# A change to a kernel

A Trainium2 kernel in Tile. Each change is traced through the code before it is run; then its result is given, and at the end why.

## The inputs

From the reference program:

~~~python
D_MODEL = 1024
BATCH = 1
SEQ = 256
DEPTH = 1
HGRN_EXPAND = 128
HGRN_WIDTH = D_MODEL
HGRN_HEADS = HGRN_WIDTH // HGRN_EXPAND
HGRN_HEAD_V = HGRN_WIDTH // HGRN_HEADS
HGRN_CHUNK = 16
POOL_WINDOWS = (2, 4, 8, 16)
POOL_GROUPS = len(POOL_WINDOWS)
POOL_WIDTH = D_MODEL
POOL_GROUP_DIM = POOL_WIDTH // POOL_GROUPS
D_FF = 4 * D_MODEL
IN_COLS = 4 * HGRN_WIDTH + POOL_WIDTH + 2 * D_MODEL
DEEPNORM_ALPHA = (2.0 * DEPTH) ** 0.25
DEEPNORM_BETA = (8.0 * DEPTH) ** -0.25
LN_EPS = 1e-5
RMS_EPS = 1e-6
N_MEM = 256
EPS = 1e-6
NEG = -1e30
ROPE_THETA = 10000.0
MOBA_HEADS = 8
MOBA_HD = 64
MOBA_WIDTH = MOBA_HEADS * MOBA_HD
MOBA_BLOCK = 256
MOBA_TOPK = 3
Q_CHUNK = 128
GMLP_GROUPS = 8
GMLP_GD = 64
GMLP_WIDTH = GMLP_GROUPS * GMLP_GD
GMLP_CHUNK = 128
N_BRANCH = 2
IN_COLS_2 = 3 * MOBA_WIDTH + 2 * GMLP_WIDTH + N_BRANCH * D_MODEL
XA_HEADS = 4
XA_HD = 128
XA_WIDTH = XA_HEADS * XA_HD
PEER_HEADS = 8
PEER_NKEYS = 128
PEER_N = PEER_NKEYS * PEER_NKEYS
PEER_DQ = 256
def setup_inputs(seed=0):
    out = dict(first_inputs(seed))
    for name, value in second_inputs(seed + 1).items():
        if name != "x":
            out[name + "_2"] = value
    return out
def setup_inputs(seed=0):
    import zlib
    import numpy as np
    out = dict(_drawn_inputs(seed))
    spreads = {}
    factors = {'lb_logits': 3.216,
     'hgrn_norm_g': 3.805,
     'norm_mix_g_2': 4.353,
     'gmlp_norm_g_2': 6.915,
     'norm_xa_g_2': 8.0,
     'norm_mem_g_2': 8.0,
     'norm_ffn_g_2': 27.84,
     'final_g_2': 31.91}
    for name, (base, spread) in spreads.items():
        noise = np.random.default_rng([zlib.crc32(name.encode()), seed]).standard_normal(out[name].shape)
        drawn = base * np.exp(spread * noise) if base else spread * noise
        out[name] = __import__('jax').numpy.asarray(drawn.astype(out[name].dtype))
    for name, factor in factors.items():
        out[name] = (out[name] * factor).astype(out[name].dtype)
    return out
~~~

## The kernel

This version passes the check below. Parts that the changes do not touch are left out, as marked.

~~~python
import math
import concourse.bass as bass
import concourse.tile as tile
from concourse import mybir
from concourse._compat import with_exitstack
from contextlib import ExitStack
F32 = mybir.dt.float32
F32R = mybir.dt.float32r
I32 = mybir.dt.int32
U32 = mybir.dt.uint32
AF = mybir.ActivationFunctionType
OP = mybir.AluOpType
AX = mybir.AxisListType
P = 128
T = 256
D = 1024
ALPHA = 2.0 ** 0.25
# ... lines 18 to 23 left out
def kernel_body(ctx: ExitStack, tc: tile.TileContext, A: dict, out: bass.AP, dbg=None):
    nc = tc.nc
    V, S, G, PE = nc.vector, nc.scalar, nc.gpsimd, nc.tensor
    const = ctx.enter_context(tc.tile_pool(name="const", bufs=1))
    keep = ctx.enter_context(tc.tile_pool(name="keep", bufs=1))
    raw_p = ctx.enter_context(tc.tile_pool(name="raw", bufs=3))
    sm = ctx.enter_context(tc.tile_pool(name="sm", bufs=2))
    ps_n = ctx.enter_context(tc.tile_pool(name="ps_n", bufs=4, space=bass.MemoryType.PSUM))
# ... lines 32 to 37 stand in the diff
        return big.tile(list(shape), dt, tag="b", name=name)
    def t2(name, shape=(P, 512), dt=F32):
        return sm.tile(list(shape), dt, tag="t2", name=name, bufs=8)
    def bank(pool, name, shape=(P, 512)):
        return pool.tile(list(shape), F32, tag="k", name=name)
    def bn(name):
        return bank(ps_n, name)
    def bp(name, shape=(P, 2, T)):
        return bank(ps_p, name, shape)
    def bs(name, shape=(P, 4, P)):
        return bank(ps_s, name, shape)
    def f32(ap):
        return ap.bitcast(F32)
    def tok(t):
        return slice(t * P, t * P + P)
    ALL = slice(0, T)
    sides = []
    def side(gen, rate=1.0):
# ... lines 56 to 62 stand in the diff
                s[2] -= 1.0
                if next(s[0], None) is None:
                    sides.remove(s)
                    break
    def finish(*which):
        for s in which:
            if s in sides:
                for _ in s[0]:
                    pass
                sides.remove(s)
    def stream(src, n, first=2048):
        c = 0
        while c < n:
            w = min(first if c == 0 else 2048, n - c)
            raw = raw_p.tile([P, 2048], F32, tag="raw", name="raw")
            nc.sync.dma_start(raw[:, :w], src[:, c:c + w])
            for o in range(0, w, 1024):
                pc = spl_p.tile([P, 2, 1024], F32R, tag="w", name="w")
                S.activation(pc[:, 0, :], raw[:, o:o + 1024], AF.Copy)
# ... lines 82 to 88 stand in the diff
        def parts():
            r = []
            for k in range(nk):
                if cur[1] == 1024:
                    cur[0], cur[1] = next(st), 0
                r.append((cur[0], cur[1]))
                cur[1] += P
            return r
        def block(o, b, pp, ts):
            for k in range(nk):
                (hi, lo), f = pp[k]
                PE.matmul(o, hi[:, f:f + P], xh(b, k, ts), start=(k == 0), stop=False)
                PE.matmul(o, hi[:, f:f + P], xl(b, k, ts), start=False, stop=False)
                PE.matmul(o, lo[:, f:f + P], xh(b, k, ts), start=False, stop=(k == nk - 1))
# ... lines 103 to 108 stand in the diff
                    if b % 2:
                        pump()
                evac(0, 4, ps, tok(t))
        for b0 in range(4 if head else 0, nblk, 2):
            ps = bp("pt")
            for j in range(2):
                block(ps[:, j, :], b0 + j, parts(), ALL)
                if cur[1] == 1024:
                    pump()
            evac(b0, 2, ps, ALL)
# ... lines 119 to 125 stand in the diff
        ps = [[bn("pn") for _ in range(nh)] for _ in range(2)]
        st = stream(src, nk * n)
        def part(t, pc, k0):
            hi, lo = pc
            for kk in range(pks):
                k = k0 + kk
                for i, (xx, ww) in enumerate(((xh, hi), (xl, hi), (xh, lo))):
                    for h in range(nh):
                        PE.matmul(ps[t][h], xx(k, t), ww[:, kk * n + h * 512:kk * n + h * 512 + 512],
                                  start=(k == 0 and i == 0), stop=(k == nk - 1 and i == 2))
        npc = nk // pks
        held = []
        for i in range(npc):
            pc = next(st)
            if i < npc - tail:
                for t in range(2):
                    part(t, pc, i * pks)
                pump()
# ... lines 144 to 149 stand in the diff
                    pump()
            evac(t, ps[t])
    def xt_of(pair):
        hi, lo = pair
        return (lambda k, t: hi[:, k, tok(t)]), (lambda k, t: lo[:, k, tok(t)])
    def split_to(hi, lo, src):
        S.activation(hi, src, AF.Copy)
        V.tensor_tensor(lo, src, f32(hi), OP.subtract)
    def sigmoid(dst, src):
        S.activation(dst, src, AF.Tanh, scale=0.5)
        V.tensor_scalar(dst, dst, 0.5, 0.5, op0=OP.mult, op1=OP.add)
    def xpair(name):
        return (keep.tile([P, 8, T], F32R, tag="xh", name=name + "h"),
                keep.tile([P, 8, T], F32R, tag="xl", name=name + "l"))
# ... lines 164 to 166 left out
    xs = xpair("x")
    for h in range(4):
        k2 = slice(h * 2, h * 2 + 2)
        nc.scalar.dma_start(xT[:, k2, :], A["xT"][:, k2, :])
    for h in range(4):
        k2 = slice(h * 2, h * 2 + 2)
        split_to(xs[0][:, k2, :], xs[1][:, k2, :], xT[:, k2, :])
    ident = const.tile([P, P], F32, name="ident")
    G.memset(ident, 1.0)
    G.affine_select(ident, ident, pattern=[[1, P]], compare_op=OP.is_equal, fill=0.0, base=0, channel_multiplier=-1)
    hg, psc, g_mix, g_xa, g_mem, g_ffn = (pvec[:, i, :] for i in range(2, 8))
    epsb = const.tile([P, 1], F32, name="epsb")
    G.memset(epsb, RMS_EPS)
    iof = const.tile([P, P], F32, name="iof")
    G.iota(iof, pattern=[[1, P]], base=0, channel_multiplier=0, allow_small_or_imprecise_dtypes=True)
    def rsqrt(src, mul, eps):
        v = sm.tile([P, 1], F32, tag="rs_v", name="rs_v")
        s = sm.tile([P, 1], I32, tag="rs_s", name="rs_s")
        y = sm.tile([P, 1], F32, tag="rs_y", name="rs_y")
        a = sm.tile([P, 1], F32, tag="rs_a", name="rs_a")
# ... lines 187 to 209 stand in the diff
            jk = t2("jk")
            S.activation(jk, z[:, i * 512:i * 512 + 512], AF.Square, accum_out=ss[:, i:i + 1])
        if w > 512:
            V.tensor_tensor(ss[:, 0:1], ss[:, 0:1], ss[:, 1:2], OP.add)
        return rsqrt(ss[:, 0:1], 1.0 / w, RMS_EPS)
    def to_t(half, t, pair, gv=None):
        hi, lo = pair
        for q in range(2):
            src = half(q)
            ps = bs("tr")
            for k in range(4):
                PE.transpose(ps[:, k, :], src[:, k * P:(k + 1) * P], ident)
            k4 = slice(q * 4, q * 4 + 4)
            if gv is None:
                fr = ps
            else:
# ... lines 226 to 238 stand in the diff
    le = const.tile([P, 2, 8], F32, name="le")
    V.tensor_tensor(lmx, pvec[:, 0, :], pvec[:, 1, :], OP.max)
    for i in range(2):
        V.tensor_tensor(le[:, i, :], pvec[:, i, :], lmx, OP.subtract)
    S.activation(le, le, AF.Exp)
    V.tensor_tensor(lmx, le[:, 0, :], le[:, 1, :], OP.add)
    V.reciprocal(lmx, lmx)
    V.tensor_tensor(lb, le[:, 0, :], lmx, OP.mult)
    V.tensor_scalar(oml, lb, -0.5, 0.5, op0=OP.mult, op1=OP.add)
    V.tensor_tensor(lb, lb, oml, OP.add)
    def h4(name):
        x = big.tile([P, 2, 4, T], F32, tag="b", name=name)
        return x[:, 0], x[:, 1]
    msk = {}
    def masks():
        for nm in ("d", 16, 32):
            m = big.tile([P, P], I32, name=f"mask{nm}", bufs=1)
            if nm == "d":
                G.memset(m, 1)
                G.affine_select(m, m, pattern=[[1, P]], compare_op=OP.is_ge, fill=0.0, base=0, channel_multiplier=-1)
                G.affine_select(m, m, pattern=[[-16, 8], [0, 16]], compare_op=OP.is_ge, fill=0.0, base=0,
                                channel_multiplier=1)
            else:
                G.memset(m, 0)
                for s in range(0, P, 2 * nm):
                    G.memset(m[s:s + nm, s + nm:s + 2 * nm], 1)
            msk[nm] = m
    masks()
    scm = big.tile([P, 4, T], F32, name="scm", bufs=1)
    G.memset(scm, 1.0)
    G.memset(scm.rearrange("p h (c s) -> p (h c) s", s=16)[:, :, 0:1], 0.0)
    onesm = big.tile([P, P], F32, name="onesm", bufs=1)
    G.memset(onesm, 1.0 / P)
# ... lines 272 to 276 left out
    cm = big.tile([P, P], F32, name="cm", bufs=1)
    G.memset(cm, 0.0)
    G.affine_select(cm, cm, pattern=[[-1, P]], compare_op=OP.is_ge, fill=NEG, base=0, channel_multiplier=1)
    hst = [None, None]
    def proj_fq(u):
        h0 = u * 4
# ... lines 283 to 299 left out
    def hgrn(u):
        h0 = u * 4
# ... lines 302 to 313 left out
        S.activation(eng, gc, AF.Exp, scale=-1.0)
# ... lines 315 to 350 left out
        for nm, kk, qq in (("d", eng, qd[16]), (16, kd[16], qd[16]), (32, kd[32], qd[32])):
# ... lines 352 to 366 left out
        ps = bs("hs")
        for h in range(4):
            PE.matmul(ps[:, h, :], x128[:, h, 0:P], x128[:, h, P:T], start=True, stop=True)
        S.activation(sx, ps, AF.Copy)
        yield 1
        for t in range(2):
            ps = bs("ho")
            for h in range(4):
                c = slice((h0 + h) * P, (h0 + h + 1) * P)
                PE.matmul(ps[:, h, :], val[:, t, c], sc[t][:, h, :], start=True, stop=(t == 0))
                if t:
                    PE.matmul(ps[:, h, :], val[:, 0, c], sx[:, h, :], start=False, stop=True)
            sq = t2("sq", (P, 4, P))
            S.activation(sq, ps, AF.Square)
            V.tensor_copy(oT[:, h0:h0 + 4, tok(t)], ps)
            yield 1
            ps = bs("hm")
            PE.matmul(ps, onesm, sq, start=True, stop=True)
            S.activation(rr[:, h0:h0 + 4, tok(t)], ps, AF.Ln, bias=epsb)
            yield 1
    def hgrn_end():
        S.activation(rr, rr, AF.Exp, scale=-0.5)
        for h in range(8):
            V.scalar_tensor_tensor(oT[:, h, :], oT[:, h, :], hg[:, h:h + 1], rr[:, h, :], op0=OP.mult, op1=OP.mult)
            if h % 4 == 3:
                yield 1
        for h in range(0, 8, 2):
            c = slice(h, h + 2)
            V.tensor_tensor(oT[:, c, :], oT[:, c, :], sgo[:, c, :], OP.mult)
            split_to(os_[0][:, c, :], os_[1][:, c, :], oT[:, c, :])
            yield 1
    def evac_v(t, ps):
        for h in range(2):
            S.activation(val[:, t, h * 512:h * 512 + 512], ps[h], AF.Copy)
    proj_fq(0)
    proj_fq(1)
# ... lines 403 to 409 stand in the diff
        g = b // 2
        src = pv
        for i in range(g + 1):
            n = 1 << i
            dst = t2("pw", (P, 2, T))
            G.tensor_copy(dst[:, :, :n], src[:, :, :n])
            G.tensor_tensor(dst[:, :, n:], src[:, :, n:], src[:, :, :T - n], OP.add)
            src = dst
        pl = t2("pl", (P, 2, T))
        V.tensor_tensor(pl[:, :, :16], src[:, :, :16], rc[:, g:g + 1, :].to_broadcast([P, 2, 16]), OP.mult)
        V.tensor_scalar(pl[:, :, 16:], src[:, :, 16:], 1.0 / WINDOWS[g], None, op0=OP.mult)
        V.tensor_tensor(pl, pl, pv, OP.subtract)
        split_to(pls[0][:, b:b + 2, :], pls[1][:, b:b + 2, :], pl)
    def evac_p(b, n, ps, ts):
        pv = t2("pv", (P, 2, T))
# ... lines 425 to 433 stand in the diff
            sigmoid(dst[:, b:b + n, ts], ps)
# ... lines 435 to 440 stand in the diff
    def evac_b(b, n, ps, ts):
        for j in range(2):
            V.scalar_tensor_tensor(sgb[:, b + j, :], ps[:, j, :], psc[:, b + j:b + j + 1], sgb[:, b + j, :],
                                   op0=OP.mult, op1=OP.mult)
    gemm_t(A["w_pool"], 8, 2, ((lambda b, k, ts: pls[0][:, (b // 2) * 2 + k, ts]),
                               (lambda b, k, ts: pls[1][:, (b // 2) * 2 + k, ts])), evac_b)
    finish(sde)
    sga = b8("sga")
    gemm_t(A["w_ga"], 8, 8, xk_of(xs), evac_sig(sga))
    ms_ = (b8("mh", dt=F32R), b8("ml", dt=F32R))
    def evac_a(b, n, ps, ts):
        m = t2("mg", (P, 2, T))
        V.tensor_tensor(m, ps, sga[:, b:b + 2, :], OP.mult)
        V.tensor_tensor(m, m, sgb[:, b:b + 2, :], OP.add)
        split_to(ms_[0][:, b:b + 2, :], ms_[1][:, b:b + 2, :], m)
    gemm_t(A["w_a"], 8, 8, xk_of(os_), evac_a)
    xn = b8("xn", (P, 2, D))
    nc.gpsimd.dma_start(xn, A["xn"])
    gb1 = b8("gb1", (P, 2, D))
    for i, nm in enumerate(("ln1_g", "ln1_b")):
        nc.gpsimd.dma_start(gb1[:, i, :], A[nm].to_broadcast([P, D]))
# ... lines 462 to 472 stand in the diff
        r = t2("r", (P, n, 512 // n))
        S.activation(r, ps, AF.Relu)
# ... lines 475 to 491 stand in the diff
            (lambda k, t: hs[k // 8][1][:, k % 8, tok(t)])), evac_down, tail=4)
    if dbg:
        dbg("x2", x2)
    rope = b8("rope", (P, 2, 2, 32))
    nc.gpsimd.dma_start(rope, A["rope"])
    qk = [b8(f"qk{i}", (P, 4, T)) for i in range(2)]
    def evac_qk(i):
        def f(t, ps):
            p4 = ps[0].rearrange("p (h two d) -> p h two d", two=2, d=32)
            cs = rope[:, t, 0, None, None, :].to_broadcast([P, 8, 2, 32])
            sn = rope[:, t, 1, None, :].to_broadcast([P, 8, 32])
            a = t2("ra", (P, 8, 2, 32))
            b = t2("rb", (P, 8, 2, 32))
            V.tensor_tensor(a, p4, cs, OP.mult)
            V.tensor_tensor(b[:, :, 0, :], p4[:, :, 1, :], sn, OP.mult)
            V.tensor_tensor(b[:, :, 1, :], p4[:, :, 0, :], sn, OP.mult)
# ... lines 508 to 520 stand in the diff
    gemm_n(A["w2_v"], 8, 512, xt_of(h2s), evac_av)
    def softmax(e, n, m, scale):
        mx = sm.tile([P, n], F32, tag=f"mx{n}", name="mx")
        V.tensor_reduce(mx, e, AX.X, OP.max)
        V.tensor_tensor(e, e, mx[:, :, None].to_broadcast([P, n, m]), OP.subtract)
        S.activation(e, e, AF.Exp, scale=scale)
        V.tensor_reduce(mx, e, AX.X, OP.add)
        V.reciprocal(mx, mx)
# ... lines 529 to 569 stand in the diff
        S.activation(ug[:, b:b + n, ts], ps, AF.Gelu_apprx_tanh)
    gng = b8("gng", (P, 512))
    nc.gpsimd.dma_start(gng, A["gmlp_g"].to_broadcast([P, 512]))
    wsT = b8("wsT", (P, 12, P))
    bsb = wsT[:, 8:12, :]
    wsT = wsT[:, 0:8, :]
    nc.gpsimd.dma_start(wsT, A["w_s"])
    G.affine_select(wsT, wsT, pattern=[[0, 8], [1, P]], compare_op=OP.is_ge, fill=0.0, base=0, channel_multiplier=-1)
    for s in range(2):
        nc.gpsimd.dma_start(bsb[s * 64:s * 64 + 64], A["b_s"][s:s + 1].to_broadcast([64, 4, P]))
    gvn = b8("gvn", (P, 2, 512))
    def evac_gv(t, ps):
        g = gvn[:, t, :]
        S.activation(g, ps[0], AF.Gelu_apprx_tanh)
        r = rms_scale(g, 512)
        V.scalar_tensor_tensor(g, g, r, gng, op0=OP.mult, op1=OP.mult)
    gemm_n(A["w2_gv"], 8, 512, xt_of(h2s), evac_gv)
    gemm_t(A["w2_u"], 4, 8, xk_of(h2s), evac_u)
    zs = (b8("zh", (P, 4, T), F32R), b8("zl", (P, 4, T), F32R))
    def gating():
        for t in range(2):
            ps = bs("gz")
            for g in range(8):
                PE.matmul(ps[(g % 2) * 64:(g % 2) * 64 + 64, g // 2, :], gvn[:, t, g * 64:g * 64 + 64], wsT[:, g, :],
                          start=True, stop=True)
            z = t2("z", (P, 4, P))
            V.tensor_tensor(z, ps, bsb, OP.add)
            V.tensor_tensor(z, z, ug[:, :, tok(t)], OP.mult)
            split_to(zs[0][:, :, tok(t)], zs[1][:, :, tok(t)], z)
            yield 1
    sdg = side(gating(), 0.3)
    sda = side(attend(), 0.8)
    sga2 = b8("sga2")
    sgb2 = b8("sgb2")
    gemm_t(A["w2_ga"], 8, 8, xk_of(h2s), evac_sig(sga2))
# ... lines 605 to 610 stand in the diff
    finish(sda)
    def evac_ya(b, n, ps, ts):
        m = t2("mg", (P, 2, T))
        V.tensor_tensor(m, ps, sga2[:, b:b + 2, :], OP.mult)
        V.tensor_tensor(m, m, sgb2[:, b:b + 2, :], OP.add)
        split_to(m2s[0][:, b:b + 2, :], m2s[1][:, b:b + 2, :], m)
    gemm_t(A["moba_w"], 8, 4, xk_of(oas), evac_ya)
    h3s = xpair("h3")
    def residual(pair, gv):
        def f(t, ps):
            for h in range(2):
                c = slice(h * 512, h * 512 + 512)
# ... lines 623 to 639 stand in the diff
        dbg("x3", x2)
# ... lines 641 to 647 stand in the diff
        e = b8("e", (P, 4, T))
        for j in range(0, 4, 2):
            ps = bs("xs", (P, 2, T))
            for u in range(2):
                PE.matmul(ps[:, u, :], xq[:, j + u, tok(t)], mk[:, j + u, :], start=True, stop=True)
            S.activation(e[:, j:j + 2, :], ps, AF.Copy)
        softmax(e, 4, T, P ** -0.5)
        es.append(e)
    gemm_n(A["xa_v"], 8, 512, xt_of(mTs), evac_mv)
    for t in range(2):
        e = es[t]
        pts = []
        for s in range(2):
            ps = bs("tr")
            for h in range(4):
                PE.transpose(ps[:, h, :], e[:, h, tok(s)], ident)
            pt = t2("pt", (P, 4, P))
            S.activation(pt, ps, AF.Copy)
            pts.append(pt)
        ps = bs("xo")
        for h in range(4):
            for s in range(2):
                PE.matmul(ps[:, h, :], mvv[:, s, h * P:h * P + P], pts[s][:, h, :], start=(s == 0), stop=(s == 1))
        split_to(oxs[0][:, :, tok(t)], oxs[1][:, :, tok(t)], ps)
    h4s = xpair("h4")
    gemm_n(A["xa_o"], 4, 1024, xt_of(oxs), residual(h4s, g_ffn), tail=4)
    if dbg:
        dbg("x4", x2)
    phase.close()
    big = ctx.enter_context(tc.tile_pool(name="act", bufs=13))
    spl_p = ctx.enter_context(tc.tile_pool(name="spl2", bufs=3))
    skT = b8("skT", (P, 16, P))
    nc.gpsimd.dma_start(skT, A["subkeys"])
    sco = [b8(f"sco{t}", (P, 16, P)) for t in range(2)]
# ... lines 682 to 688 left out
    I1, I2, GH, GL = (rt[:, i, :] for i in range(4))
    done = [0]
    def routing():
        tmp = []
        for t in range(2):
# ... lines 694 to 697 left out
            cs = ra[:, 512:1152].rearrange("p (h a b) -> p h a b", a=10, b=8)
# ... lines 699 to 705 left out
        for hp in range(16):
# ... lines 707 to 711 left out
        for t in range(2):
            va, ixf, cs, tv, gf, rf, c9, js, ii, ix, tp, gr, re = tmp[t]
# ... lines 714 to 721 left out
            for h in range(8):
                top16(tv[:, h, :], tp[:, h, :], cs[:, h, :, :].rearrange("p a b -> p (a b)"))
                yield 1
# ... lines 725 to 728 left out
            V.scalar_tensor_tensor(c9, gf, 9.0, rf, op0=OP.is_equal, op1=OP.mult)
            V.tensor_scalar(js[:, 0], gf, -1.0, 0.0, op0=OP.add, op1=OP.max)
            V.tensor_tensor(js[:, 0], js[:, 0], c9, OP.add)
            V.tensor_tensor(js[:, 1], rf, c9, OP.subtract)
            V.tensor_scalar(gf, gf, 1.0, 8.0, op0=OP.is_equal, op1=OP.mult)
            V.tensor_tensor(js[:, 1], js[:, 1], gf, OP.add)
            yield 1
            V.tensor_tensor(rf, tv, tv[:, :, 0:1].to_broadcast([P, 8, 16]), OP.subtract)
            S.activation(tv, rf, AF.Exp)
            sm8 = sm.tile([P, 8], F32, tag="sm8", name="sm8")
            V.tensor_reduce(sm8, tv, AX.X, OP.add)
            V.reciprocal(sm8, sm8)
            V.tensor_tensor(ii[:, 2], tv, sm8[:, :, None].to_broadcast([P, 8, 16]), OP.mult)
            yield 1
            for w in range(2):
                eq = b8("eq", (P, 8, 16, 16))
                for q in range(2):
                    hh = slice(q * 4, q * 4 + 4)
                    V.tensor_tensor(eq[:, hh].rearrange("p h k j -> p (h k) j"),
                                    js[:, w, hh].rearrange("p h k -> p (h k)")[:, :, None].to_broadcast([P, 64, 16]),
                                    iof[:, None, 0:16].to_broadcast([P, 64, 16]), OP.is_equal)
                    yield 1
                for h in range(8):
                    V.tensor_tensor(eq[:, h], eq[:, h], ixf[:, h, w, None, :].to_broadcast([P, 16, 16]), OP.mult)
                    if h % 4 == 3:
                        yield 1
                for q in range(2):
# ... lines 756 to 761 stand in the diff
            V.tensor_copy(rt[:, 0:2, tok(t)], ps[:, 0:2, :])
            gh = sm.tile([P, P], F32R, tag="gh", name="gh", bufs=1)
            S.activation(gh, ps[:, 2, :], AF.Copy)
            V.tensor_copy(GH[:, tok(t)], f32(gh))
            V.tensor_tensor(GL[:, tok(t)], ps[:, 2, :], GH[:, tok(t)], OP.subtract)
            yield 1
# ... lines 768 to 785 stand in the diff
        def evac(b, n, ps, ts):
            S.activation(act[g][:, b:b + n, :], ps, AF.Gelu_apprx_tanh)
# ... lines 788 to 813 stand in the diff
        st = stream(A["peer_up"][:, g * 8192:(g + 1) * 8192], 8192)
        for i0 in range(0, 8, 2):
            wh = t2("wh", (P, 2, T), F32R)
            wl = t2("wl", (P, 2, T), F32R)
            src = act[g][:, i0:i0 + 2, :]
            split_to(wh, wl, src)
            for j in range(2):
                hi, lo = next(st)
                beg = first and i0 == 0 and j == 0
                end = last and i0 == 6 and j == 1
                for t in range(2):
                    for n, (x, w) in enumerate(((wh, hi), (wl, hi), (wh, lo))):
                        for h in range(2):
                            PE.matmul(yps[t][h], x[:, j, tok(t)], w[:, h * 512:h * 512 + 512], start=(beg and n == 0),
# ... lines 828 to 831 left out
    finish(sdr)
    sr = side(route(0, 4), 0.6)
    for g in range(6, 13):
        down(g)
    finish(sr)
# ... lines 837 to 839 left out
    sr = side(route(4, 6), 0.6)
# ... lines 841 to 844 left out
    finish(sr)
# ... lines 846 to 860 left out
def _layout(inputs):
# ... lines 862 to 869 left out
    def tok(x):
        return np.ascontiguousarray(x.reshape(2, P, D).transpose(1, 0, 2))
# ... lines 872 to 881 left out
    for nm in ("ln1_g", "ln1_b", "ln2_g", "ln2_b"):
# ... lines 883 to 886 left out
    for i, nm in enumerate(("w_q", "w_f", "w_i", "w_o", "w_p", "w_ga", "w_gb")):
# ... lines 888 to 894 left out
    for i, nm in enumerate(("w2_q", "w2_k", "w2_v", "w2_u", "w2_gv")):
        r[nm] = (tl if nm == "w2_u" else nat)(w[:, i * 512:(i + 1) * 512])
    for i, nm in enumerate(("w2_ga", "w2_gb")):
# ... lines 898 to 933 left out
~~~

## The check

Each version is built for the chip and then run in the instruction-level simulator with its race detector on. The run must end, and the outputs must be finite and agree with the reference within bounds. A version can fail by a data race, a semaphore race, a deadlock, NaN or inf, wrong values, a read of memory that it has not written, or a refusal by the build. The simulator fills memory that was never written with NaN and refuses most reads of bytes that still belong to an earlier tile. Tile gives a tile its slot at its first write; tiles of one tag take their slots in the order in which the code first writes them, while other ready work may be reordered; a deadlock over slots is found when the kernel is built.

## Change 1, to the kernel above

~~~diff
--- before.py
+++ after.py
@@ -32,6 +32,7 @@
     ps_p = ctx.enter_context(tc.tile_pool(name="ps_p", bufs=2, space=bass.MemoryType.PSUM))
     ps_s = ctx.enter_context(tc.tile_pool(name="ps_s", bufs=2, space=bass.MemoryType.PSUM))
     phase = ctx.enter_context(ExitStack())
+    ctx.enter_context(tc.manual_schedule(engines={mybir.EngineType.PE}))
     big = phase.enter_context(tc.tile_pool(name="big", bufs=10))
     spl_p = phase.enter_context(tc.tile_pool(name="spl", bufs=6))
     def b8(name, shape=(P, 8, T), dt=F32):
@@ -56,7 +57,15 @@
         s = [gen, rate, 0.0]
         sides.append(s)
         return s
+    deferred = []
+    def later(fn, n=1):
+        deferred.append([n, fn])
     def pump():
+        for d in list(deferred):
+            d[0] -= 1
+            if d[0] <= 0:
+                deferred.remove(d)
+                d[1]()
         for s in list(sides):
             s[2] += s[1]
             while s[2] >= 1.0:
@@ -82,7 +91,7 @@
                 V.tensor_tensor(pc[:, 1, :], raw[:, o:o + 1024], f32(pc[:, 0, :]), OP.subtract)
                 yield pc[:, 0, :], pc[:, 1, :]
             c += w
-    def gemm_t(src, nblk, nk, xs, evac, head=0, first=2048):
+    def gemm_t(src, nblk, nk, xs, evac, head=0, first=2048, pre=None):
         xh, xl = xs
         st = stream(src, nblk * nk * P, first)
         cur = [None, 1024]
@@ -103,6 +112,8 @@
         if head:
             hp = [parts() for _ in range(4)]
             for t in range(2):
+                if pre:
+                    pre(t)
                 ps = bp("pth", (P, 4, P))
                 for b in range(4):
                     block(ps[:, b, :], b, hp[b], tok(t))
@@ -119,7 +130,7 @@
     def xk_of(pair):
         hi, lo = pair
         return (lambda b, k, ts: hi[:, k, ts]), (lambda b, k, ts: lo[:, k, ts])
-    def gemm_n(src, nk, n, xs, evac, tail=2):
+    def gemm_n(src, nk, n, xs, evac, tail=2, pre=None):
         xh, xl = xs
         nh = n // 512
         pks = 1024 // n
@@ -144,6 +155,8 @@
             else:
                 held.append((pc, i * pks))
         for t in range(2):
+            if pre:
+                pre(t)
             for i, (pc, k0) in enumerate(held):
                 part(t, pc, k0)
                 if i % 2:
@@ -187,23 +200,25 @@
         V.tensor_scalar(v, src, mul, eps, op0=OP.mult, op1=OP.add)
         V.tensor_scalar(s, v.bitcast(I32), 1, None, op0=OP.logical_shift_right)
         V.tensor_scalar(y.bitcast(I32), s, -1.0, float(0x5F3759DF), op0=OP.mult, op1=OP.add)
+        c = 1.0
         for _ in range(3):
             V.scalar_tensor_tensor(a, y, y, v, op0=OP.mult, op1=OP.mult)
-            V.tensor_scalar(a, a, -0.5, 1.5, op0=OP.mult, op1=OP.add)
-            V.tensor_tensor(y, y, a, OP.mult)
+            V.scalar_tensor_tensor(y, a, -3.0 * c * c, y, op0=OP.add, op1=OP.mult)
+            c = -2.0 * c ** 3
+        V.tensor_scalar(y, y, 1.0 / c, None, op0=OP.mult)
         return y
-    def layer_norm(z, gb, dst):
+    def add_norm(x, ps, gb, dst):
         st = sm.tile([P, 2, 6], F32, tag="bst", name="bst")
         mv = sm.tile([P, 2], F32, tag="bmv", name="bmv")
-        for i in range(2):
-            V.bn_stats(st[:, i, :], z[:, i * 512:i * 512 + 512])
+        cs = [slice(h * 512, h * 512 + 512) for h in range(2)]
+        for h, c in enumerate(cs):
+            V.scalar_tensor_tensor(x[:, c], x[:, c], ALPHA, ps[h], op0=OP.mult, op1=OP.add)
+            V.bn_stats(st[:, h, :], x[:, c])
         V.bn_aggr(mv, st)
         r = rsqrt(mv[:, 1:2], 1.0, LN_EPS)
-        for h in range(2):
-            c = slice(h * 512, h * 512 + 512)
-            V.tensor_scalar(dst[:, c], z[:, c], mv[:, 0:1], r, op0=OP.subtract, op1=OP.mult)
-            V.tensor_tensor(dst[:, c], dst[:, c], gb[:, 0, c], OP.mult)
-            V.tensor_tensor(dst[:, c], dst[:, c], gb[:, 1, c], OP.add)
+        for c in cs:
+            V.scalar_tensor_tensor(dst[:, c], x[:, c], mv[:, 0:1], gb[:, 0, c], op0=OP.subtract, op1=OP.mult)
+            V.scalar_tensor_tensor(dst[:, c], dst[:, c], r, gb[:, 1, c], op0=OP.mult, op1=OP.add)
     def rms_scale(z, w=1024):
         ss = sm.tile([P, 2], F32, tag="ss", name="ss")
         for i in range(w // 512):
@@ -226,13 +241,15 @@
                 fr = t2("trs", (P, 4, P))
                 V.tensor_tensor(fr, ps, gv[:, k4, None].to_broadcast([P, 4, P]), OP.mult)
             split_to(hi[:, k4, tok(t)], lo[:, k4, tok(t)], fr)
+    pend = [None, None]
+    def go(t):
+        pend[t]()
     def norm_t(src, t, pair, gv):
         r = rms_scale(src)
-        def half(q):
-            h = t2("nrm")
-            V.tensor_scalar(h, src[:, q * 512:q * 512 + 512], r, None, op0=OP.mult)
-            return h
-        to_t(half, t, pair, gv)
+        hq = [t2("nrm") for _ in range(2)]
+        for q in range(2):
+            V.tensor_scalar(hq[q], src[:, q * 512:q * 512 + 512], r, None, op0=OP.mult)
+        pend[t] = lambda: to_t(lambda q: hq[q], t, pair, gv)
     lb = const.tile([P, 8], F32, name="lb")
     oml = const.tile([P, 8], F32, name="oml")
     lmx = const.tile([P, 8], F32, name="lmx")
@@ -403,7 +420,7 @@
     val = b8("val", (P, 2, D))
     oT = b8("oT")
     rr = b8("rr")
-    sd0 = side(hgrn(0))
+    sd0 = side(hgrn(0), 1.3)
     gemm_n(A["w_i"], 8, 1024, xt_of(xs), evac_v)
     pls = (b8("plh", dt=F32R), b8("pll", dt=F32R))
     def pool_side(b, pv):
@@ -425,9 +442,8 @@
         V.tensor_copy(pv, ps)
         pool_side(b, pv)
     finish(sd0)
-    sd1 = side(hgrn(1))
+    sd1 = side(hgrn(1), 1.3)
     gemm_t(A["w_p"], 8, 8, xk_of(xs), evac_p)
-    finish(sd1)
     sgo = b8("sgo")
     def evac_sig(dst):
         def f(b, n, ps, ts):
@@ -435,6 +451,7 @@
         return f
     gemm_t(A["w_o"], 8, 8, xk_of(xs), evac_sig(sgo))
     os_ = (b8("oh", dt=F32R), b8("ol", dt=F32R))
+    finish(sd1)
     sde = side(hgrn_end())
     sgb = b8("sgb")
     gemm_t(A["w_gb"], 8, 8, xk_of(xs), evac_sig(sgb))
@@ -462,11 +479,8 @@
     x1 = b8("x1", (P, 2, D))
     x1s = xpair("x1")
     def evac_mix(t, ps):
-        for h in range(2):
-            c = slice(h * 512, h * 512 + 512)
-            V.scalar_tensor_tensor(xn[:, t, c], xn[:, t, c], ALPHA, ps[h], op0=OP.mult, op1=OP.add)
-        layer_norm(xn[:, t, :], gb1, x1[:, t, :])
-        to_t(lambda q: x1[:, t, q * 512:q * 512 + 512], t, x1s)
+        add_norm(xn[:, t, :], ps, gb1, x1[:, t, :])
+        pend[t] = lambda: to_t(lambda q: x1[:, t, q * 512:q * 512 + 512], t, x1s)
     gemm_n(A["w_out"], 8, 1024, xt_of(ms_), evac_mix, tail=4)
     hs = [(b8(f"f{i}h", dt=F32R), b8(f"f{i}l", dt=F32R)) for i in range(4)]
     def evac_up(b, n, ps, ts):
@@ -475,17 +489,14 @@
         V.tensor_tensor(r, r, r, OP.mult)
         hi, lo = (x[:, b % 8:b % 8 + n, ts] for x in hs[b // 8])
         split_to(hi, lo, r)
-    gemm_t(A["w_up"], 32, 8, xk_of(x1s), evac_up, head=4)
+    gemm_t(A["w_up"], 32, 8, xk_of(x1s), evac_up, head=4, pre=go)
     gb2 = b8("gb2", (P, 2, D))
     for i, nm in enumerate(("ln2_g", "ln2_b")):
         nc.gpsimd.dma_start(gb2[:, i, :], A[nm].to_broadcast([P, D]))
     x2 = keep.tile([P, 2, D], F32, name="x2")
     h2s = xpair("h2")
     def evac_down(t, ps):
-        for h in range(2):
-            c = slice(h * 512, h * 512 + 512)
-            V.scalar_tensor_tensor(x1[:, t, c], x1[:, t, c], ALPHA, ps[h], op0=OP.mult, op1=OP.add)
-        layer_norm(x1[:, t, :], gb2, x2[:, t, :])
+        add_norm(x1[:, t, :], ps, gb2, x2[:, t, :])
         norm_t(x2[:, t, :], t, h2s, g_mix)
     gemm_n(A["w_down"], 32, 1024,
            ((lambda k, t: hs[k // 8][0][:, k % 8, tok(t)]),
@@ -508,13 +519,15 @@
             V.tensor_tensor(a[:, :, 0, :], a[:, :, 0, :], b[:, :, 0, :], OP.subtract)
             V.tensor_tensor(a[:, :, 1, :], a[:, :, 1, :], b[:, :, 1, :], OP.add)
             af = a.rearrange("p h two d -> p (h two d)")
-            pt = bs("tr")
-            for k in range(4):
-                PE.transpose(pt[:, k, :], af[:, k * P:k * P + P], ident)
-            S.activation(qk[i][:, :, tok(t)], pt, AF.Copy)
+            def turn():
+                pt = bs("tr")
+                for k in range(4):
+                    PE.transpose(pt[:, k, :], af[:, k * P:k * P + P], ident)
+                S.activation(qk[i][:, :, tok(t)], pt, AF.Copy)
+            later(turn, 2)
         return f
     for i, nm in enumerate(("w2_q", "w2_k")):
-        gemm_n(A[nm], 8, 512, xt_of(h2s), evac_qk(i), tail=4 if i == 0 else 2)
+        gemm_n(A[nm], 8, 512, xt_of(h2s), evac_qk(i), tail=4 if i == 0 else 2, pre=None if i else go)
     av = b8("av", (P, 2, 512))
     def evac_av(t, ps):
         S.activation(av[:, t, :], ps[0], AF.Copy)
@@ -529,41 +542,55 @@
         V.tensor_tensor(e, e, mx[:, :, None].to_broadcast([P, n, m]), OP.mult)
     oas = (b8("oah", (P, 4, T), F32R), b8("oal", (P, 4, T), F32R))
     def attend():
-        for t in range(2):
+        units = [(t, h0) for t in range(2) for h0 in (0, 4)]
+        es, ps_ = {}, {}
+        def scores(i):
+            t, h0 = units[i]
             nk = P * (t + 1)
-            for h0 in (0, 4):
-                e = b8("e", (P, 4, nk))
-                for j in range(2):
-                    ps = bs("as", (P, 2, T))
-                    for u in range(2):
-                        h = h0 + j + 2 * u
-                        r = slice((h % 2) * 64, (h % 2) * 64 + 64)
-                        PE.matmul(ps[:, u, :nk], qk[0][r, h // 2, tok(t)], qk[1][r, h // 2, :nk],
-                                  start=True, stop=True)
-                    V.tensor_tensor(e[:, j::2, t * P:nk], ps[:, :, t * P:nk],
-                                    cm[:, None, :].to_broadcast([P, 2, P]), OP.add)
-                    if t:
-                        S.activation(e[:, j::2, :P], ps[:, :, :P], AF.Copy)
+            es[i] = e = b8("e", (P, 4, nk))
+            for j in range(2):
+                ps = bs("as", (P, 2, T))
+                for u in range(2):
+                    h = h0 + j + 2 * u
+                    r = slice((h % 2) * 64, (h % 2) * 64 + 64)
+                    PE.matmul(ps[:, u, :nk], qk[0][r, h // 2, tok(t)], qk[1][r, h // 2, :nk], start=True, stop=True)
+                V.tensor_tensor(e[:, j::2, t * P:nk], ps[:, :, t * P:nk], cm[:, None, :].to_broadcast([P, 2, P]),
+                                OP.add)
+                if t:
+                    S.activation(e[:, j::2, :P], ps[:, :, :P], AF.Copy)
+        def turn(i):
+            t, h0 = units[i]
+            ps_[i] = []
+            for s in range(t + 1):
+                ps = bs("tr")
+                for h in range(4):
+                    PE.transpose(ps[:, h, :], es[i][:, h, tok(s)], ident)
+                pt = t2("pt", (P, 4, P))
+                S.activation(pt, ps, AF.Copy)
+                ps_[i].append(pt)
+        def output(i):
+            t, h0 = units[i]
+            ps = bs("ao", (P, 2, P))
+            for h in range(4):
+                o = ps[(h % 2) * 64:(h % 2) * 64 + 64, h // 2, :]
+                for s in range(t + 1):
+                    PE.matmul(o, av[:, s, (h0 + h) * 64:(h0 + h) * 64 + 64], ps_[i][s][:, h, :], start=(s == 0),
+                              stop=(s == t))
+            c = (slice(None), slice(h0 // 2, h0 // 2 + 2), tok(t))
+            split_to(oas[0][c], oas[1][c], ps)
+        for i in range(4 + 3):
+            if 0 <= i - 3:
+                output(i - 3)
                 yield 1
-                softmax(e, 4, nk, 0.125)
+            if 0 <= i - 2 < 4:
+                turn(i - 2)
                 yield 1
-                pts = []
-                for s in range(t + 1):
-                    ps = bs("tr")
-                    for h in range(4):
-                        PE.transpose(ps[:, h, :], e[:, h, tok(s)], ident)
-                    pt = t2("pt", (P, 4, P))
-                    S.activation(pt, ps, AF.Copy)
-                    pts.append(pt)
+            if i < 4:
+                scores(i)
                 yield 1
-                ps = bs("ao", (P, 2, P))
-                for h in range(4):
-                    o = ps[(h % 2) * 64:(h % 2) * 64 + 64, h // 2, :]
-                    for s in range(t + 1):
-                        PE.matmul(o, av[:, s, (h0 + h) * 64:(h0 + h) * 64 + 64], pts[s][:, h, :], start=(s == 0),
-                                  stop=(s == t))
-                c = (slice(None), slice(h0 // 2, h0 // 2 + 2), tok(t))
-                split_to(oas[0][c], oas[1][c], ps)
+            if i < 4:
+                t, h0 = units[i]
+                softmax(es[i], 4, P * (t + 1), 0.125)
                 yield 1
     ug = b8("ug", (P, 4, T))
     def evac_u(b, n, ps, ts):
@@ -605,6 +632,18 @@
     gemm_t(A["w2_gb"], 8, 8, xk_of(h2s), evac_sig(sgb2))
     finish(sdg)
     m2s = (b8("m2h", dt=F32R), b8("m2l", dt=F32R))
+    mem = b8("mem", (P, 2, D))
+    nc.gpsimd.dma_start(mem, A["mem"])
+    mTs = (b8("mTh", dt=F32R), b8("mTl", dt=F32R))
+    def mem_side():
+        for t in range(2):
+            norm_t(mem[:, t, :], t, mTs, g_mem)
+            f = pend[t]
+            for _ in range(3):
+                yield 1
+            f()
+            yield 1
+    sdm = side(mem_side())
     def evac_yb(b, n, ps, ts):
         V.tensor_tensor(sgb2[:, b:b + 2, :], ps, sgb2[:, b:b + 2, :], OP.mult)
     gemm_t(A["gmlp_w"], 8, 4, xk_of(zs), evac_yb)
@@ -623,17 +662,13 @@
                 V.tensor_tensor(x2[:, t, c], x2[:, t, c], ps[h], OP.add)
             norm_t(x2[:, t, :], t, pair, gv)
         return f
-    mem = b8("mem", (P, 2, D))
-    nc.gpsimd.dma_start(mem, A["mem"])
-    mTs = (b8("mTh", dt=F32R), b8("mTl", dt=F32R))
-    for t in range(2):
-        norm_t(mem[:, t, :], t, mTs, g_mem)
     mk = b8("mk", (P, 4, T))
     def evac_mk(b, n, ps, ts):
         S.activation(mk[:, b:b + n, ts], ps, AF.Copy)
     mvv = b8("mvv", (P, 2, 512))
     def evac_mv(t, ps):
         S.activation(mvv[:, t, :], ps[0], AF.Copy)
+    finish(sdm)
     gemm_n(A["w2_out"], 8, 1024, xt_of(m2s), residual(h3s, g_xa), tail=4)
     gemm_t(A["xa_k"], 4, 8, xk_of(mTs), evac_mk)
     if dbg:
@@ -641,7 +676,7 @@
     xq = b8("xq", (P, 4, T))
     def evac_xq(b, n, ps, ts):
         S.activation(xq[:, b:b + n, ts], ps, AF.Copy)
-    gemm_t(A["xa_q"], 4, 8, xk_of(h3s), evac_xq, head=4)
+    gemm_t(A["xa_q"], 4, 8, xk_of(h3s), evac_xq, head=4, pre=go)
     oxs = (b8("oxh", (P, 4, T), F32R), b8("oxl", (P, 4, T), F32R))
     es = []
     for t in range(2):
@@ -756,6 +791,8 @@
                     hh = slice(q * 4, q * 4 + 4)
                     V.tensor_reduce(ii[:, w, hh], eq[:, hh], AX.X, OP.add)
                     yield 1
+            yield 1
+            yield 1
             ps = bs("rt")
             for i in range(3):
                 PE.transpose(ps[:, i, :], ii[:, i].rearrange("p h k -> p (h k)"), ident)
@@ -768,18 +805,20 @@
     def evac_pq(b, n, ps, ts):
         q = t2("pq", (P, n, 512 // n))
         S.activation(q, ps, AF.Copy)
-        for t in range(2):
-            if not ts.start <= t * P < ts.stop:
-                continue
-            pp = bs("sk", (P, n, P))
-            for j in range(n):
-                PE.matmul(pp[:, j, :], q[:, j, t * P - ts.start:t * P - ts.start + P], skT[:, b + j, :],
-                          start=True, stop=True)
-            S.activation(sco[t][:, b:b + n, :], pp, AF.Copy)
-        if ts.stop == T:
-            done[0] = b + n
+        def scores():
+            for t in range(2):
+                if not ts.start <= t * P < ts.stop:
+                    continue
+                pp = bs("sk", (P, n, P))
+                for j in range(n):
+                    PE.matmul(pp[:, j, :], q[:, j, t * P - ts.start:t * P - ts.start + P], skT[:, b + j, :],
+                              start=True, stop=True)
+                S.activation(sco[t][:, b:b + n, :], pp, AF.Copy)
+            if ts.stop == T:
+                done[0] = b + n
+        later(scores, 1)
     sdr = side(routing(), 1.5)
-    gemm_t(A["peer_q"], 16, 8, xk_of(h4s), evac_pq, head=4)
+    gemm_t(A["peer_q"], 16, 8, xk_of(h4s), evac_pq, head=4, pre=go)
     act = {}
     def down(g):
         act[g] = b8(f"act{g}")
@@ -788,26 +827,32 @@
         gemm_t(A["peer_down"][:, g * 8192:(g + 1) * 8192], 8, 8, xk_of(h4s), evac)
     def route(g0, ng):
         n = ng * 8
-        for t0 in range(0, T, 8):
-            ps = bs("gt", (P, 8, n))
-            o1 = big.tile([P, 8, P], F32R, tag="o1", name="o1", bufs=2)
-            eq = t2("eq", (P, 8, n))
-            oh = t2("oh", (P, 8, n), F32R)
-            ol = t2("ol", (P, 8, n), F32R)
-            for u in range(6):
-                G.tensor_scalar(o1[:, u, :], iof, I1[:, t0 + u:t0 + u + 1], None, op0=OP.is_equal)
-            V.tensor_tensor(o1[:, 6:8, :], iof[:, None, :].to_broadcast([P, 2, P]),
-                            I1[:, t0 + 6:t0 + 8, None].to_broadcast([P, 2, P]), OP.is_equal)
-            V.tensor_tensor(eq, iof[:, None, g0 * 8:g0 * 8 + n].to_broadcast([P, 8, n]),
-                            I2[:, t0:t0 + 8, None].to_broadcast([P, 8, n]), OP.is_equal)
-            for o, g in ((oh, GH), (ol, GL)):
-                V.tensor_tensor(o, eq, g[:, t0:t0 + 8, None].to_broadcast([P, 8, n]), OP.mult)
-            for u in range(8):
-                for i, o2 in enumerate((oh, ol)):
-                    PE.matmul(ps[:, u, :], o1[:, u, :], o2[:, u, :], start=(i == 0), stop=(i == 1))
-            for g in range(g0, g0 + ng):
-                a = act[g][:, :, t0:t0 + 8]
-                V.tensor_tensor(a, a, ps[:, :, (g - g0) * 8:(g - g0) * 8 + 8].rearrange("p t i -> p i t"), OP.mult)
+        prev = None
+        for t0 in range(0, T + 8, 8):
+            if t0 < T:
+                o1 = big.tile([P, 8, P], F32R, tag="o1", name="o1", bufs=2)
+                eq = t2("eq", (P, 8, n))
+                oh = t2("oh", (P, 8, n), F32R)
+                ol = t2("ol", (P, 8, n), F32R)
+                for u in range(6):
+                    G.tensor_scalar(o1[:, u, :], iof, I1[:, t0 + u:t0 + u + 1], None, op0=OP.is_equal)
+                V.tensor_tensor(o1[:, 6:8, :], iof[:, None, :].to_broadcast([P, 2, P]),
+                                I1[:, t0 + 6:t0 + 8, None].to_broadcast([P, 2, P]), OP.is_equal)
+                V.tensor_tensor(eq, iof[:, None, g0 * 8:g0 * 8 + n].to_broadcast([P, 8, n]),
+                                I2[:, t0:t0 + 8, None].to_broadcast([P, 8, n]), OP.is_equal)
+                for o, g in ((oh, GH), (ol, GL)):
+                    V.tensor_tensor(o, eq, g[:, t0:t0 + 8, None].to_broadcast([P, 8, n]), OP.mult)
+            if prev:
+                s0, p1, ph, pl = prev
+                ps = bs("gt", (P, 8, n))
+                for u in range(8):
+                    for i, o2 in enumerate((ph, pl)):
+                        PE.matmul(ps[:, u, :], p1[:, u, :], o2[:, u, :], start=(i == 0), stop=(i == 1))
+                for g in range(g0, g0 + ng):
+                    a = act[g][:, :, s0:s0 + 8]
+                    V.tensor_tensor(a, a, ps[:, :, (g - g0) * 8:(g - g0) * 8 + 8].rearrange("p t i -> p i t"),
+                                    OP.mult)
+            prev = (t0, o1, oh, ol)
             yield 1
     yps = [[None, None], [None, None]]
     def up(g, first, last):
~~~

### Trace

1. Hunks in order.
- `manual_schedule(engines={PE})` wraps the whole body.
- `later`/`deferred` are run at the head of `pump`. `pre` hooks are added to `gemm_t` (head path) and `gemm_n` (tail path).
- `rsqrt` gets a scaled Newton step. `layer_norm` becomes `add_norm`.
- `norm_t` keeps two `nrm` tiles (tag `t2`, 8 slots) and stores a closure in `pend[t]`.
- The `hgrn` rates become 1.3, and `finish(sd1)` moves behind `w_o`.
- `evac_mix` and `evac_down` defer their transposes to `go`.
- `evac_qk` defers `turn` by two pumps.
- `attend` becomes a pipeline over four units with `e` tiles (tag `b`, 10 slots).
- `mem`, `mTs` and `mem_side` move before `gmlp_w`.
- `routing` gets two more yields, `evac_pq` defers its scores by one pump, and `route` lags one trip.

2. `rsqrt` algebra. True step: y(1.5 - 0.5 y²v). Let the stored value be Y = c·y. Then `a` = Y²v = c²y²v, and the new Y is (a - 3c²)·Y = c³·y(y²v - 3) = -2c³·y(1.5 - 0.5y²v). The code sets `c = -2.0 * c ** 3`, giving -2, 16, -8192. The last line multiplies by `1.0 / c`. The same value results, and fp32 holds these scales. In `add_norm`, ((x-mean)·g)·r + b equals the old form, and the operands are [P,1] scalars and SBUF tensors. The PSUM operand `ps[h]` is one of two tensor inputs, as allowed.

3. Are the `pre` hooks traced before the reads? `w_up`: `hp` is collected, then `pre(t)` writes `x1s` for `tok(t)`, then `block(..., tok(t))` reads it; the `ALL` blocks follow both. `w2_q`: n=512, so `pks`=2, nk=8 and `npc`=4. With `tail=4`, `i < npc - tail` is never true, so no part runs before `pre`. `xa_q` and `peer_q` use `head=4`. All four close by trace order.

4. Is `pend` overwritten wrongly? `mem_side` takes `f = pend[t]` at once, and `finish(sdm)` stands before `w2_out`, whose `residual` refills `pend`. `xa_k` leaves it alone. Each deferred closure has its own `t`, `a` and `hq`. Closed by `f = pend[t]`.

5. Deferred work at the end of a gemm. The `turn` closures of `w2_k` need two pumps. `w2_v` has `npc`=4 and tail 2, so it pumps twice before its tail, and `attend` starts later. For the last `evac_pq`, a pump must come from `down`; the lines around the first `down` calls are left out. `pump` runs deferred entries before sides, so `done[0]` is set before routing looks.

6. `route`: the range has 33 trips for T=256. Trip 0 fills, trips 1 to 31 fill and consume `prev`, and trip 32 consumes t0=248. `o1` has 2 slots: o1(n+1) is written while o1(n) is live, and o1(n+2) waits for the matmuls of n, which precede it in trace. `t2` holds 3 new tiles per trip, so at most 6 live from this side against 8.

7. Now the PE order. The outermost addition names PE as manually scheduled, so PE instructions keep the order of the code while Tile still makes each tile wait for a free slot. Which gemm holds more weight pieces than its pool has slots? In phase one `spl` has 6. `w_up` and `xa_q` hold 4 and `tail=4` holds 4, so these fit.

8. `peer_q` comes after `phase.close()`, where `spl_p = ctx.enter_context(tc.tile_pool(name="spl2", bufs=3))`. `stream` looks `spl_p` up when it runs, so its `w` tiles come from these 3 slots. One piece is 1024 columns. `parts()` with nk=8 takes 8·128 = 1024 columns, thus one piece per block. `hp = [parts() for _ in range(4)]` takes pieces W0, W1, W2, W3.

9. Run of the head loop in PE order. t=0: block 0 reads W0, block 1 W1, block 2 W2, block 3 W3. t=1: blocks 0 to 3 read W0 to W3 again. W0, W1 and W2 fill the three slots. W3's first write (`S.activation(pc[:, 0, :], ...)`) needs one of them released. W0's last reader is t=1 block 0. In code order that matmul stands behind t=0 block 3, which reads W3. So W3 waits for t=1 block 0, t=1 block 0 waits on the PE queue behind t=0 block 3, and that waits for W3: a cycle.

10. Why did the version before not meet it? PE work was free to reorder. After t=0 block 2, the t=1 matmuls of blocks 0 to 2 could run into the second `pth` bank (`ps_p` has 2), releasing W0 and letting W3 be written. The new PE constraint removes that way out. The moved `pre(t)` changes nothing here: it only puts transposes before each half.

11. Second place: tag `b`, 10 slots, in `w2_ga`. Live at its start: `qk0`, `qk1`, `av`, `gvn`, `wsT`, `ug`, 6 in all. `attend` at rate 0.8 takes step 1 at pump 2 (`e`0, making 7), step 2 at pump 3 and step 3 at pump 4. `sga2` makes 8. `gating` at 0.3 first steps at pump 4 and writes `zh`, `zl`, making 10. The same pump then runs `scores(1)`, whose `e`1 is the 11th, while `e`0 still awaits `turn(0)`. Both `ps_s` banks are then held by `scores(1)`. `turn(0)` and `gating`'s second half, which would free `e`0 or `gvn` and `wsT`, come later on PE and need a `ps_s` bank. This is a second slot cycle of the same kind, earlier in the code.

12. Other places: `mem` near the end of `attend` finds `av`, `oah`, `oal`, `e`2, `e`3, `zh`, `zl`, `sga2`, `sgb2` live, so it is the tenth. It fits.

13. Weighing. The arithmetic, the closures and the hooks hold. Steps 9 and 11 both give a wait cycle over slots once PE follows code order. Step 9 does not depend on pump rates and is certain under that order. The forecast is a deadlock, found when the kernel is built.

Verdict before the run: it deadlocks (chance of passing: 6 in 100).

### Result

The version deadlocked.

~~~text
DeadlockException: Deadlock detected!
Tile e_4967 (needed by I-4971, InstTensorTensor from kernel.py::557) is waiting for a slot of tag 'b' of pool 'big' (bufs=10); all of that tag's slots are held by av_4505, e_4878, gvn_4596, qk0_4295, qk1_4296, sga2_4819, ug_4588, wsT_4591, zh_4817, zl_4818.
Tile gz_5074 (needed by I-5075, InstMatmult from kernel.py::620) is waiting for a slot of tag 'k' of pool 'ps_s' (bufs=2); all of that tag's slots are held by as_4968, as_4972.
Tile w_5315 (needed by I-5316, InstActivation from kernel.py::90) is waiting for a slot of tag 'w' (without tag= or offset=, a tile's tag is its name) of pool 'spl' (bufs=6); all of that tag's slots are held by w_5095, w_5138, w_5172, w_5211, w_5238, w_5277.
Tile raw_5533 (needed by I-5534, InstDMACopy from kernel.py::87) is waiting for a slot of tag 'raw' (without tag= or offset=, a tile's tag is its name) of pool 'raw' (bufs=3); all of that tag's slots are held by raw_5275, raw_5352, raw_5424.
If the tiles on a line above must be live at the same time, raise bufs= for their tag or give some of them another tag.
  line 975, in kernel: with _tile.TileContext(nc) as tc:
~~~

## Trying a fix

Step 11 found the reported cycle: `e_4967` lacks a slot of tag 'b' (10 held), and `gz_5074` waits behind `as_4968` and `as_4972`. A repair can lower that count, also once `sgb2` joins, and should cure step 9's cycle, four held pieces against three `spl2` slots.

~~~diff
--- before.py
+++ after.py
@@ -111,15 +111,15 @@
                 PE.matmul(o, lo[:, f:f + P], xh(b, k, ts), start=False, stop=(k == nk - 1))
         if head:
-            hp = [parts() for _ in range(4)]
+            hp = [parts() for _ in range(head)]
             for t in range(2):
                 if pre:
                     pre(t)
-                ps = bp("pth", (P, 4, P))
-                for b in range(4):
+                ps = bp("pth", (P, head, P))
+                for b in range(head):
                     block(ps[:, b, :], b, hp[b], tok(t))
                     if b % 2:
                         pump()
-                evac(0, 4, ps, tok(t))
-        for b0 in range(4 if head else 0, nblk, 2):
+                evac(0, head, ps, tok(t))
+        for b0 in range(head, nblk, 2):
             ps = bp("pt")
             for j in range(2):
@@ -506,5 +506,6 @@
     rope = b8("rope", (P, 2, 2, 32))
     nc.gpsimd.dma_start(rope, A["rope"])
-    qk = [b8(f"qk{i}", (P, 4, T)) for i in range(2)]
+    qkt = b8("qkt", (P, 2, 4, T))
+    qk = [qkt[:, i] for i in range(2)]
     def evac_qk(i):
         def f(t, ps):
@@ -613,5 +614,6 @@
     gemm_n(A["w2_gv"], 8, 512, xt_of(h2s), evac_gv)
     gemm_t(A["w2_u"], 4, 8, xk_of(h2s), evac_u)
-    zs = (b8("zh", (P, 4, T), F32R), b8("zl", (P, 4, T), F32R))
+    zt = b8("zt", (P, 2, 4, T), F32R)
+    zs = (zt[:, 0], zt[:, 1])
     def gating():
         for t in range(2):
@@ -804,5 +806,5 @@
             yield 1
     def evac_pq(b, n, ps, ts):
-        q = t2("pq", (P, n, 512 // n))
+        q = t2("pq", (P, n, ts.stop - ts.start))
         S.activation(q, ps, AF.Copy)
         def scores():
@@ -819,5 +821,5 @@
         later(scores, 1)
     sdr = side(routing(), 1.5)
-    gemm_t(A["peer_q"], 16, 8, xk_of(h4s), evac_pq, head=4, pre=go)
+    gemm_t(A["peer_q"], 16, 8, xk_of(h4s), evac_pq, head=2, pre=go)
     act = {}
     def down(g):
~~~

Each merged pair fills one existing slot, adding no memory. At `scores(1)` nine tiles are live; after `sgb2` the peak is nine again. `peer_q` holds two pieces against three slots, and `q` takes its width from `ts`, so two-block halves fit. Risks are a left-out caller with another `head`, and left-out routing tiles that may now cycle in the 13-slot pool. Those keep the odds moderate. Chance of passing: 76 in 100.

The patched version passed the check.

The patched version passed the check, though it was not run on a chip, so the slot cycle is gone. It cures the fault without added order. It gives up part of the `peer_q` head: two blocks instead of four stand between `go(0)` and `go(1)`. The run does not show that the `zt` or the `head=2` hunks were needed alone. The risk about left-out callers and routing was a guess. No other printed place needs mending.

## Why change 1 failed

The rule is the stated one: a slot is given at first write, and tiles of one tag are first written in code order. The older `attend` finished with each `e` before it wrote the next one. At the pump where `gating` writes its pair, one `e` was therefore live, and the tag's tiles came to exactly its slots.

On a chip. The build stops while the instructions are being ordered, so no program exists and nothing reaches a chip.

The trace in hindsight. Step 11 decided it.

Step 13 misleads in "both give a wait cycle over slots once PE follows code order", as far as it makes that order a condition for both. The cycle of step 11 needs no such order, because `ps_s` banks and tag `b` slots are handed out in code order anyway. It is no less certain than step 9's, since the pump rates are fixed numbers, and it is met earlier.

Steps 9 and 10, on `peer_q`, were never run by themselves: the message names no `spl2` tile, and the patched version avoids that place with `head=2`. They rest on a guess at what `manual_schedule` does. Step 5 left the pump after the last `evac_pq` to unprinted lines. The patched version defers that work in the same way and gave right values, so the last scores were written before they were read.

To carry over. When a side generator is turned into a pipeline that starts a unit before finishing the previous one, count the live tiles of each shared tag at every pump, in all the work that shares the tag. Where the count exceeds the slots, check whether the step that frees a slot itself needs a slot, such as a PSUM bank, held by the waiting one.
